# A change to a kernel

A Trainium2 kernel in raw Bass. Each change is traced through the code before it is run; then its result is given, and at the end why.

## The inputs

From the reference program:

~~~python
D_MODEL = 1024
BATCH = 1
SEQ = 512
DEPTH = 1
N_HEADS_A = 8
HEAD_DIM_A = 64
N_IDX_HEADS = 16
IDX_DIM = 64
TOPK_MAX = 256
N_HEADS_B = 8
QK_NOPE_DIM = 64
QK_ROPE_DIM = 32
V_DIM_B = 64
Q_LORA = 384
KV_LORA = 256
D_MIX = N_HEADS_A * HEAD_DIM_A + N_HEADS_B * V_DIM_B
D_FF = 2816
ROPE_THETA = 10000.0
EPS = 1e-6
Q_BLOCK = 128
PROJ_SIZES = (
    N_HEADS_A * HEAD_DIM_A,
    HEAD_DIM_A,
    HEAD_DIM_A,
    N_IDX_HEADS * IDX_DIM,
    IDX_DIM,
    N_IDX_HEADS,
    Q_LORA,
    KV_LORA,
    QK_ROPE_DIM,
)
D_PROJ = sum(PROJ_SIZES)
CTX_LEN = 256
GRID_W = 64
D_CONV = 1024
CONV_W = 3
N_Q_HEADS = 8
N_KV_HEADS = 2
HEAD_DIM = 128
GROUP = N_Q_HEADS // N_KV_HEADS
N_MOD = 9
Q_W = N_Q_HEADS * HEAD_DIM
KV_W = N_KV_HEADS * HEAD_DIM
PIECE_WIDTHS = (D_CONV, D_CONV, D_CONV, Q_W, KV_W, KV_W, 2 * D_MODEL)
D_IN = int(sum(PIECE_WIDTHS))
SPLITS = tuple(int(s) for s in np.cumsum(PIECE_WIDTHS)[:-1])
_drawn_inputs = setup_inputs
def setup_inputs(seed=0):
    out = dict(first_inputs(seed))
    for name, value in second_inputs(seed + 1).items():
        if name != "x":
            out[name + "_2"] = value
    return out
def setup_inputs(seed=0):
    import zlib
    import numpy as np
    out = dict(_drawn_inputs(seed))
    spreads = {}
    factors = {'g_q_lat': 5.279,
     'g_kv_lat': 3.717,
     'ctx_2': 8.0,
     'c_ctx_2': 3.475,
     'b_mod_2': 2.702,
     'norm1_g_2': 3.57,
     'norm3_g_2': 3.589,
     'q_norm_g_2': 8.0,
     'k_norm_g_2': 8.0}
    for name, (base, spread) in spreads.items():
        noise = np.random.default_rng([zlib.crc32(name.encode()), seed]).standard_normal(out[name].shape)
        drawn = base * np.exp(spread * noise) if base else spread * noise
        out[name] = __import__('jax').numpy.asarray(drawn.astype(out[name].dtype))
    for name, factor in factors.items():
        out[name] = (out[name] * factor).astype(out[name].dtype)
    return out
~~~

## The kernel

This version passes the check below. Parts that the changes do not touch are left out, as marked.

~~~python
import concourse.bass as bass
from concourse import mybir
from contextlib import ExitStack
P = 128
F32 = mybir.dt.float32
F32R = mybir.dt.float32r
ACT = mybir.ActivationFunctionType
ALU = mybir.AluOpType
AX = mybir.AxisListType
ds = bass.ds
T, TC, D, DFF = 512, 256, 1024, 2816
KD = D // P
# ... lines 13 to 16 left out
NMOD = 9
# ... lines 18 to 28 left out
for _name, _n in (("g_ffn1", 8), ("g_mix", 8), ("g_ffn2", 8), ("g_final", 8), ("g_q_lat", 3), ("g_kv_lat", 2),
                  ("norm1", 8), ("norm2", 8), ("norm3", 8), ("final", 8), ("q_norm", 1), ("k_norm", 1),
                  ("b_mod", NMOD * KD), ("conv", 24), ("c", 8), ("c_ctx", 8)):
    VEC[_name] = (_at, _n)
    _at += _n
NVEC = _at
class Count:
    def __init__(self, sem):
        self.sem, self.n, self.turn = sem, 0, 0
    def inc(self, ins):
        self.n += 1
        return ins.then_inc(self.sem, 1)
    def settle(self, eng, ins):
        self.inc(ins)
        eng.wait_ge(self.sem, self.turn + self.n)
def build(nc, inp, out):
    ctx = ExitStack()
    with ctx:
        def sb(name, shape, dt=F32, st=ctx):
            return st.enter_context(nc.sbuf_tensor(name, shape, dt))
        def sem(name):
            return ctx.enter_context(nc.semaphore(name))
# ... lines 51 to 56 left out
        ident, ones = sb("ident", [P, P]), sb("ones", [P, P])
        vecs = sb("vecs", [P, NVEC])
# ... lines 59 to 61 left out
        RB = sb("RB", [P, T])
        CV2 = sb("CV2", [P, KD, 2])
        MOD = sb("MOD", [P, NMOD * KD, 2])
# ... lines 65 to 71 left out
        MW = [sb(f"MW{s}", [P, KD, P], F32, ff) for s in range(2)]
# ... lines 73 to 90 left out
        TA = sb("TA", [P, 2, T], F32, early)
# ... lines 92 to 106 left out
        QT = sb("QT", [P, HC, T], F32, a2)
        KT = sb("KT", [P, KVC, TK], F32, a2)
        V2 = sb("V2", [P, TK // P, KVC * P], F32, a2)
        PT2 = sb("PT2", [P, TK // P, 4, P], F32, a2)
        TX = sb("TX", [P, 2, T], F32, a2)
        PX = sb("PX", [P, P], F32, a2)
        a2.close()
        PS = ctx.enter_context(nc.psum_tensor("PS", [P, 8 * 512], F32))
        B = [PS[:, i * 512:(i + 1) * 512] for i in range(8)]
        G, U, CG, CU = (B[0], B[2]), (B[1], B[3]), (B[4], B[6]), (B[5], B[7])
        w_loaded = [sem(f"w_loaded{s}") for s in range(2)]
        w_hi, w_lo = sem("w_hi"), sem("w_lo")
        pe_done = sem("pe_done")
        psum_free = sem("psum_free")
        h_split = sem("h_split")
        gate_done = sem("gate_done")
# ... lines 123 to 128 stand in the diff
        rope_y, rope_mm, rope_out = sem("rope_y"), sem("rope_mm"), sem("rope_out")
        lat_out = sem("lat_out")
        a_loaded = sem("a_loaded")
        ix_mm, ix_relu, ix_acc = sem("ix_mm"), sem("ix_relu"), sem("ix_acc")
        v_zero, v_mm, v_out = sem("v_zero"), sem("v_mm"), sem("v_out")
        pj_mm, pj_y, pj_sw, pj_out = sem("pj_mm"), sem("pj_y"), sem("pj_sw"), sem("pj_out")
        at_s, at_m, at_e, at_r, at_t, at_c = (sem(f"at_{c}") for c in "smertc")
        at_v, at_h, at_o = sem("at_v"), sem("at_h"), sem("at_o")
        conv_s = sem("conv_s")
        y_split, y_part = sem("y_split"), sem("y_part")
        ga_done = sem("ga_done")
        hn_sq, hn_mm, hn_rms, hn_z, hn_sw, hn_out = (sem(f"hn_{c}") for c in ("sq", "mm", "rms", "z", "sw", "out"))
        b_loaded = sem("b_loaded")
        v2_mm, v2_out = sem("v2_mm"), sem("v2_out")
        at2_s, at2_m, at2_e, at2_r, at2_t, at2_c = (sem(f"at2_{c}") for c in "smertc")
        at2_v, at2_h, at2_o = sem("at2_v"), sem("at2_h"), sem("at2_o")
        mix_s = sem("mix_s")
        ctx_loaded, ctx_tp, ctx_out = sem("ctx_loaded"), sem("ctx_tp"), sem("ctx_out")
        act_s, dve_s, pool_s, c2_s = sem("act_s"), sem("dve_s"), sem("pool_s"), sem("c2_s")
        out_s = sem("out_s")
        def vec(name, k=0):
            return vecs[:, VEC[name][0] + k:VEC[name][0] + k + 1]
# ... lines 151 to 155 left out
            return [(plan(c), plan(KD // 2)) for c in CHUNKS]
        def loaded(b0, u, i=0):
            return i * 32 + 16 * sum(dmas[(b0 + u) % 2:b0 + u + 1:2])
        ffn1 = plan_ffn()
        w_in_b = [plan(1, 4 if j == 4 else 1 if j == 9 else 2) for j in range(10)][0]
        v_b, pj_b = plan(1), plan(2, 3)
        wo_b = plan(KD // 2)
        ffn2 = plan_ffn()
        ffn3 = plan_ffn()
        conv_b, bg_b, gc_b, ga_b = plan(KD), plan(KD // 2), plan(KD), plan(KD // 2)
        q_b, k_b, v2_b = plan(HC // 2), plan(1), plan(1)
        ba_b, wo2_b = plan(KD // 2), plan(KD // 2)
        ffn4 = plan_ffn()
        NB = len(dmas)
        NF = DFF // P
        G0 = {"ffn1": 0, "ffn2": NF, "ffn3": 2 * NF, "conv": 3 * NF, "gc": 3 * NF + KD, "ffn4": 3 * NF + 2 * KD}
# ... lines 172 to 177 stand in the diff
        HALVED = ((2, 0), (2, 1), (8, 0))
        block = ctx.enter_context(nc.Block())
        def stage(eng, b0, n, straight=False):
            lead = n if straight else 2 if b0 == 0 else 0
            for j in range(lead):
                yield b0 + j, j, (b0 + j) % 2, (loaded(b0, j + 1) if b0 + j + 1 < len(dmas) else None)
            if lead < n:
                with eng.Fori(0, (n - lead) // 2) as i:
                    for u in range(lead, lead + 2):
                        yield i * 2 + (b0 + u), i * 2 + u, (b0 + u) % 2, i * 32 + loaded(b0, u + 1)
        def after(b, n):
            return None if isinstance(b, int) and b + n < 1 else b + n
        def wait(eng, s, value):
            if value is not None:
                eng.wait_ge(s, value)
# ... lines 193 to 204 left out
        def items_of(n):
            found = []
            for half, t in enumerate(W_IN_TILES[2 * n:2 * n + 2]):
# ... lines 208 to 215 left out
        COPIED = [[h for h, t in enumerate(W_IN_TILES[2 * n:2 * n + 2]) if t[0] != "lat"] for n in range(10)]
# ... lines 217 to 252 left out
        norm2 = Norm(x_src, KD, T, lambda k: vec("g_ffn2", k), n_dst,
                     ready=lambda k: (psum_free, wo_b + k // 2 + 1))
# ... lines 255 to 259 left out
        def modulated(which, src, tok, dst, ready):
            i, v = MODULATED[which][1] - 1, MODULATED[which][2]
            return Norm(src, KD, tok, lambda k: GS[:, which, k:k + 1], dst,
                        shift=lambda k: MOD[:, i * KD + k, v:v + 1], ready=ready)
# ... lines 264 to 272 left out
        def hn_of(b):
            return [i for i, h in enumerate(HN) if h[0] == b]
        def hn_waves(b):
            return [hn_of(b)[w:w + 2] for w in range(0, len(hn_of(b)), 2)]
        def hn_bank(i):
            b, other, half, tok = HN[i][:4]
            return (G, U)[half][(b + other) % 2][:, 0:tok]
        UNITS2 = [(g, q, e) for g in range(KVC) for q in range(NT) for e in range(4)]
        @block.sync
        def _(sp):
            sp.dma_start(XIN[:, :, :], inp["x"][0].rearrange("(t p) d -> p t d", p=P)).then_inc(x_loaded, 16)
            for dst, src in ((ident, "ident"), (vecs, "vecs")):
                sp.dma_start(dst[:, :], inp[src]).then_inc(c_loaded, 16)
            def weights(w, k0, kn, c0, n):
                return w[k0 * P:(k0 + kn) * P, :].rearrange("(k p) n -> p k n", p=P)[:, :, ds(c0, n)]
            def mods(b0, j, s, m0):
                if m0 is None:
                    return
# ... lines 291 to 297 stand in the diff
                for b, j, s, _ in stage(sp, b0, n):
                    wait(sp, w_lo, after(b, -1))
                    raw = RAW[s][:, :].rearrange("p (h k c) -> p h k c", h=2, k=KD)
                    sp.dma_start(raw[:, 0], weights(wg, 0, KD, j * P + cg, P)).then_inc(w_loaded[s], 16)
                    sp.dma_start(raw[:, 1], weights(wu, 0, KD, j * P + cu, P)).then_inc(w_loaded[s], 16)
                    mods(b0, j, s, m0)
            def pairs(b0, n, w, k0, kn, c0, straight=False, m0=None):
                for b, j, s, _ in stage(sp, b0, n, straight):
                    wait(sp, w_lo, after(b, -1))
                    raw = RAW[s][:, 0:kn * 2 * P].rearrange("p (k c) -> p k c", k=kn)
                    h = kn // 2
                    sp.dma_start(raw[:, 0:h], weights(w, k0, h, j * (2 * P) + c0, 2 * P)).then_inc(w_loaded[s], 16)
                    sp.dma_start(raw[:, h:kn], weights(w, k0 + h, kn - h, j * (2 * P) + c0, 2 * P))\
                        .then_inc(w_loaded[s], 16)
                    mods(b0, j, s, m0)
            def ffn(stages, wg, cg, wu, cu, wd, last=False, m0=None):
                k0 = 0
                for c, (kn, (bg, bd)) in enumerate(zip(CHUNKS, stages)):
                    gate_up(bg, kn, wg, cg + k0 * P, wu, cu + k0 * P, m0)
                    m1 = None if m0 is None else m0 + kn
                    pairs(bd, KD // 2, wd, k0, kn, 0, last and c == 2, m1)
                    m0 = None if m0 is None else m1 + KD // 2
                    k0 += kn
            ffn(ffn1, inp["w1_gate"][0], 0, inp["w1_up"][0], 0, inp["w1_down"][0], m0=M0["ffn1"])
            w_in, w_uq, w_ukv = inp["w_in"][0], inp["w_uq"][0], inp["w_ukv"][0]
            for n in range(10):
                b = w_in_b + n
                s = b % 2
                sp.wait_ge(w_lo, b - 1)
                raw = RAW[s][:, :].rearrange("p (h k c) -> p h k c", h=2, k=KD)
                for half, (name, j, c) in enumerate(W_IN_TILES[2 * n:2 * n + 2]):
                    for c0, width, at in (MISC if name == "misc" else ((c, P, 0),)):
                        sp.dma_start(raw[:, half, :, at:at + width],
# ... lines 331 to 336 stand in the diff
            s = v_b % 2
            sp.wait_ge(w_lo, v_b - 1)
            for k in range(2):
                sp.dma_start(RAW[s][:, k * 512:(k + 1) * 512].rearrange("p (h c) -> p h c", h=HB),
                             w_ukv[k * P:(k + 1) * P].rearrange("p (h c) -> p h c", h=HB)[:, :, 64:128])\
                    .then_inc(w_loaded[s], 16)
            for n in range(2):
                b = pj_b + n
                s = b % 2
                sp.wait_ge(w_lo, b - 1)
                sp.dma_start(RAW[s][:, 0:1152].rearrange("p (k c) -> p k c", k=3),
                             w_uq[:, n * 384:(n + 1) * 384].rearrange("(k p) n -> p k n", p=P)).then_inc(w_loaded[s], 16)
                for k in range(2):
                    sp.dma_start(RAW[s][:, 1152 + k * 256:1408 + k * 256].rearrange("p (h c) -> p h c", h=4),
                                 w_ukv[k * P:(k + 1) * P].rearrange("p (h c) -> p h c", h=HB)[:, 4 * n:4 * n + 4, 0:64])\
                        .then_inc(w_loaded[s], 16)
            pairs(wo_b, KD // 2, inp["w_out"][0], 0, KD, 0, m0=M0["wo"])
# ... lines 354 to 359 stand in the diff
            pairs(bg_b, KD // 2, w_in2, 0, KD, 0)
            gate_up(gc_b, KD, w_in2, 4608, inp["w_branch_conv_2"][0], 0)
            pairs(ga_b, KD // 2, w_in2, 0, KD, 4608 + D)
            sp.wait_ge(pe_done, ga_b)
            sp.dma_start(TX[:, :, :], inp["rope128"]).then_inc(b_loaded, 16)
            sp.dma_start(PX[:, :], inp["perms"][:, 0, :]).then_inc(b_loaded, 16)
            pairs(q_b, HC // 2, w_in2, 0, KD, 3072)
            pairs(k_b, 1, w_in2, 0, KD, 4096, True)
            pairs(v2_b, 1, w_in2, 0, KD, 4352, True)
            pairs(ba_b, KD // 2, inp["w_branch_attn_2"][0], 0, KD, 0)
            pairs(wo2_b, KD // 2, inp["w_out_2"][0], 0, KD, 0)
            ffn(ffn4, w2, 0, w2, DFF, inp["ffn2_w_out_2"][0], True)
            sp.wait_ge(tp_out, 32 * 2)
            sp.dma_start(out[0].rearrange("(t p) d -> p t d", p=P), XIN[:, :, :]).then_inc(out_s, 16)
            sp.wait_ge(out_s, 16)
        @block.tensor
        def _(pe):
# ... lines 377 to 381 left out
            def norm(m, banks_free):
                for k in range(m.n):
                    if k == 0:
                        wait(pe, psum_free, banks_free)
                    pe.wait_ge(norm_sq, m.base + k + 1)
                    pe.matmul(B[7][:, 0:m.tok], ones[:, :], SA[:, k % 2, 0:m.tok],
                              start=k == 0, stop=k == m.n - 1).then_inc(norm_mm, 1)
            def begin(b):
                pe.wait_ge(w_lo, b + 1)
                wait(pe, psum_free, after(b, -1))
            def tile(outs, wt, xs, kn, ready=None):
                for k in range(kn):
                    if ready is not None:
                        pe.wait_ge(ready[0], ready[1] + k + 1)
                    wh, wl = wt(k)
                    for o, (xh, xl) in zip(outs, xs):
                        pe.matmul(o, wh, xh(k), start=k == 0, stop=False)
                        pe.matmul(o, wh, xl(k), start=False, stop=False)
                    for o, (xh, xl) in zip(outs, xs):
                        last = pe.matmul(o, wl, xh(k), start=False, stop=k == kn - 1)
                return last
            def part(h, l, a, b):
                return (lambda k: h[:, k, a:b]), (lambda k: l[:, k, a:b])
            def mods(b0, j, s, m0):
# ... lines 406 to 415 stand in the diff
                    begin(b)
                    for half in range(2):
                        def wt(k):
                            c = (half * KD + k) * P
                            return WH[s][:, c:c + P], WL[s][:, c:c + P]
                        if half and xu:
# ... lines 422 to 430 stand in the diff
                    for half in range(2):
                        def wt(k):
# ... lines 433 to 441 stand in the diff
            XCS = XS + [part(NH, NL, T, T + TC)]
            HS = [part(HH, HL, 0, T)]
            HCS = HS + [part(HH, HL, T, T + TC)]
            def ffn(stages, m, h0, xs, hs, banks, last=False, m0=None):
                for c, (kn, (bg, bd)) in enumerate(zip(CHUNKS, stages)):
                    gate_up(bg, kn, xs, banks, (norm_lo, m.low) if c == 0 else None, m0)
                    m1 = None if m0 is None else m0 + kn
                    pairs(bd, KD // 2, hs, banks, kn, (h_split, h0), last and c == 2, m1)
                    m0 = None if m0 is None else m1 + KD // 2
                    h0 += kn
            pe.wait_ge(c_loaded, 32)
            pe.wait_ge(x_loaded, 16)
# ... lines 454 to 460 stand in the diff
                for i, (kind, half, _) in enumerate(ITEMS[n], ITEM0[n]):
                    y = COPY0[n] + COPIED[n].index(half)
                    src = SA[:, y % 2, 0:T]
                    pe.wait_ge(rope_y, y + 1)
                    if i >= 2:
                        pe.wait_ge(rope_out, i - 1)
                    o = B[4 + i % 2]
                    if kind in ("wi", "va"):
                        for t in range(NT):
                            last = pe.transpose(o[:, t * P:(t + 1) * P], src[:, t * P:(t + 1) * P], ident[:, :])
                    else:
                        if kind == "twice":
                            pe.matmul(B[6 + i % 2][:, :], PERM[:, 1, :], src, start=True, stop=True)
                        p = {"rope": 0, "twice": 2, "kr": 3}[kind]
                        last = pe.matmul(o[:, :], PERM[:, p, :], src, start=True, stop=True)
# ... lines 476 to 590 left out
            pairs(wo_b, KD // 2, XS, xb, KD, m0=M0["wo"])
            norm(norm2, ffn2[0][0])
            ffn(ffn2, norm2, H0["ffn2"], XS, HS, xb, m0=M0["ffn2"])
# ... lines 594 to 603 left out
            ffn(ffn3, norm_c1, H0["ffn3"], XCS, HCS, xcb)
# ... lines 605 to 607 left out
            gate_up(conv_b, KD, XS, xb, (norm_lo, norm_x2.low))
            pairs(bg_b, KD // 2, XS, xb, KD)
            gate_up(gc_b, KD, XS, xb, None, xu=[part(YH, YL, 0, T)], ready_u=(y_split, 0))
            pairs(ga_b, KD // 2, XS, xb, KD)
            def head_sums(b):
                for i in hn_of(b):
# ... lines 614 to 617 left out
                    pe.matmul(B[4 + i % 2][:, 0:tok], ones[:, :], SA[:, i % 2, 0:tok], start=True, stop=True)\
# ... lines 619 to 709 left out
            ffn(ffn4, norm_x3, H0["ffn4"], XS, HS, xb, True)
# ... lines 711 to 714 left out
        def _(act):
            def split(s, at, b):
                act.wait_ge(w_loaded[1 - s], at)
                wait(act, pe_done, after(b, 0))
                act.activation(WH[1 - s][:, :], RAW[1 - s][:, :], ACT.Copy).then_inc(w_hi, 1)
            def norm(m):
                for k in range(m.n):
                    act.wait_ge(*m.ready(k))
                    if k >= 2:
                        act.wait_ge(norm_mm, m.base + k - 1)
                    act.activation(SA[:, k % 2, 0:m.tok], m.src(k), ACT.Square).then_inc(norm_sq, 1)
                act.wait_ge(norm_mm, m.base + m.n)
                act.activation(RB[:, 0:m.tok], B[7][:, 0:m.tok], ACT.Sqrt, bias=eps[:, :],
                               scale=1.0 / (m.n * P)).then_inc(norm_rms, 1)
                if m.dst:
                    for k in range(m.n):
                        act.wait_ge(norm_x, m.base + k + 1)
                        act.activation(m.dst(k)[0], VA[:, k % 2, 0:m.tok], ACT.Copy).then_inc(norm_hi, 1)
            def mods(b0, j, s, m0):
                if m0 is None:
# ... lines 735 to 751 stand in the diff
                        split(s, at, b)
                    mods(b0, j, s, m0)
            def ffn(stages, tok, last=False, m0=None):
                for c, (kn, (bg, bd)) in enumerate(zip(CHUNKS, stages)):
                    gate_up(bg, kn, tok, m0)
                    m1 = None if m0 is None else m0 + kn
                    only_split(bd, KD // 2, last and c == 2, m1)
                    m0 = None if m0 is None else m1 + KD // 2
            act.wait_ge(w_loaded[0], loaded(0, 0))
            act.activation(WH[0][:, :], RAW[0][:, :], ACT.Copy).then_inc(w_hi, 1)
            act.wait_ge(c2_s, 2)
            act.wait_ge(c_loaded, 32)
            for v, name in enumerate(("c", "c_ctx")):
                last = act.activation(CV2[:, :, v], vecs[:, VEC[name][0]:VEC[name][0] + KD], ACT.Silu)
            last.then_inc(act_s, 1)
            norm(norm1)
            ffn(ffn1, T, m0=M0["ffn1"])
            norm(norm_mix)
            for n in range(10):
                b = w_in_b + n
                split(b % 2, loaded(b, 1), b)
                for i, half in enumerate(COPIED[n], COPY0[n]):
# ... lines 774 to 778 left out
                    act.activation(SA[:, i % 2, 0:T], (G, U)[half][b % 2][:, :], ACT.Copy).then_inc(rope_y, 1)
# ... lines 780 to 790 left out
            def project(n):
                b = pj_b + n
                split(b % 2, loaded(b, 1), b)
                for i in range(4):
# ... lines 795 to 797 left out
                    act.activation(SF[0:96, (i % 2) * T:(i % 2 + 1) * T], B[6][0:96, :], ACT.Copy).then_inc(pj_y, 1)
# ... lines 799 to 804 left out
            def turned(u):
# ... lines 806 to 810 left out
                act.activation(pt_of(u), B[2 + u % 2][:, 0:keys].rearrange("p (s q) -> p s q", q=P), ACT.Copy)\
                    .then_inc(at_c, 1)
            def heads(g):
# ... lines 814 to 816 left out
                act.activation(o, i, ACT.Copy).then_inc(at_h, 1)
# ... lines 818 to 827 left out
            only_split(wo_b, KD // 2, m0=M0["wo"])
            norm(norm2)
            ffn(ffn2, T, m0=M0["ffn2"])
# ... lines 831 to 836 left out
            gate_up(conv_b, KD, T, func=ACT.Copy)
            only_split(bg_b, KD // 2)
            gate_up(gc_b, KD, T, func=ACT.Sigmoid)
            for b, j, s, at in stage(act, ga_b, KD // 2):
                split(s, at, b)
                act.wait_ge(pe_done, b + 1)
                for half in range(2):
                    o = GA[:, ds(j * 2 + half, 1), :].rearrange("p a t -> p (a t)")
# ... lines 845 to 867 left out
            def turned2(u):
                n = u // 4
                for x in range(2):
# ... lines 871 to 873 left out
                    act.activation(PT2[:, 3 * x:3 * x + 3, u % 4, :],
                                   B[4 + (2 * u + x) % 3][:, 0:3 * P].rearrange("p (t q) -> p t q", q=P),
                                   ACT.Copy).then_inc(at2_c, 1)
            def heads2(n):
                act.wait_ge(at2_v, n + 1)
                g, q = n // NT, n % NT
                act.activation(NH[:, g * 4:g * 4 + 4, q * P:(q + 1) * P],
                               B[7][:, :].rearrange("p (h q) -> p h q", h=4), ACT.Copy).then_inc(at2_h, 1)
# ... lines 882 to 895 left out
        def _(dve):
            own = Count(dve_s)
# ... lines 898 to 901 left out
            def norm(m):
                dve.wait_ge(norm_rms, m.no + 1)
                own.settle(dve, dve.reciprocal(RB[:, 0:m.tok], RB[:, 0:m.tok]))
                def low(k):
                    dve.wait_ge(norm_hi, m.low + k + 1)
                    h, l = m.dst(k)
                    dve.tensor_tensor(l, VA[:, k % 2, 0:m.tok], h.bitcast(F32), ALU.subtract).then_inc(norm_lo, 1)
                for k in range(m.n):
                    if m.dst and k >= 2:
                        dve.wait_ge(norm_lo, m.low + k - 1)
                    o = VA[:, k % 2, 0:m.tok] if m.dst else m.src(k)
                    ins = dve.scalar_tensor_tensor(out=o, in0=m.src(k), scalar=m.gain(k), in1=RB[:, 0:m.tok],
                                                   op0=ALU.mult, op1=ALU.mult)
                    if m.shift:
                        own.settle(dve, ins)
                        ins = dve.tensor_scalar(o, o, m.shift(k), None, ALU.add)
                    ins.then_inc(norm_x, 1)
                    if m.dst and k:
# ... lines 920 to 935 stand in the diff
                    dve.wait_ge(psum_free, b)
                    for half, bank in enumerate((G, U)):
                        if tok > T:
                            o = CX[:, ds(j * 2 + half, 1), :].rearrange("p a t -> p (a t)")
                            dve.scalar_tensor_tensor(out=o, in0=(CG, CU)[half][s][:, 0:tok - T],
                                                     scalar=by_ctx(j * 2 + half), in1=o, op0=ALU.mult, op1=ALU.add)
                        o = X[:, ds(j * 2 + half, 1), :].rearrange("p a t -> p (a t)")
                        last = dve.scalar_tensor_tensor(out=o, in0=bank[s][:, :], scalar=by(j * 2 + half), in1=o,
# ... lines 944 to 953 stand in the diff
                    dve.wait_ge(tp_done, no * 32 + t + 1)
                    dve.tensor_copy(dst_of(t), B[t % 4][:, 0:P]).then_inc(tp_out, 1)
            dve.memset(ones[:, :], 1.0).then_inc(c2_s, 1)
            dve.wait_ge(c2_s, 1)
            dve.memset(eps[:, :], EPS).then_inc(c2_s, 1)
            dve.wait_ge(c_loaded, 32)
            dve.wait_ge(w_hi, 1)
# ... lines 961 to 966 stand in the diff
            own.settle(dve, dve.memset(VAP[:, :, :, :], 0.0))
            for n in range(10):
                b = w_in_b + n
                s = b % 2
                split(s, b)
                dve.wait_ge(pe_done, b + 1)
                for i, half in enumerate(COPIED[n], COPY0[n]):
                    dve.wait_ge(rope_y, i + 1)
                for kind, half, _ in ITEMS[n]:
                    y = (G, U)[half][s]
                    if kind == "rope":
                        own.settle(dve, dve.tensor_tensor(VA[:, half, 0:T], y[:, :], TA[:, 0, :], ALU.mult))
                    if kind == "kr":
                        own.settle(dve, dve.tensor_tensor(KPE[64:96, :], y[64:96, :], TB[64:96, 0, :], ALU.mult))
                for half, t in enumerate(W_IN_TILES[2 * n:2 * n + 2]):
                    if t[0] == "lat":
                        own.settle(dve, dve.tensor_copy(CQ[:, t[1], :], (G, U)[half][s][:, :]))
                        dve.sem_inc(lat_out, 1)
                dve.sem_inc(psum_free, 1)
                for i, (kind, half, dst) in enumerate(ITEMS[n], ITEM0[n]):
# ... lines 987 to 990 left out
                    if kind == "wi":
                        ins = dve.tensor_scalar(WI[:, :, :], turned[:, :, 96:96 + IDX_HEADS],
                                                float(IDX_HEADS * 64) ** -0.5, None, ALU.mult)
# ... lines 994 to 996 left out
                    else:
                        r, tab = (slice(64, 96), TB) if kind == "kr" else (slice(0, P), TA)
                        if kind == "twice":
                            own.settle(dve, dve.tensor_tensor(VA[:, half, 0:T], B[6 + i % 2][:, :], TA[:, 0, :], ALU.mult))
                        own.settle(dve, dve.tensor_tensor(RB[r, :], o[r, :], tab[r, 1, :], ALU.mult))
                        a, d = (KPE[r, :], KPE[r, :]) if kind == "kr" else (VA[r, half, 0:T], dst)
                        ins = dve.tensor_tensor(d, a, RB[r, :], ALU.add)
# ... lines 1004 to 1008 left out
            for q in range(1, NT):
                keys = (q + 1) * P
                acc = BIAS[:, q - 1, 0:keys]
                for h in range(IDX_HEADS):
# ... lines 1013 to 1015 left out
                    dve.scalar_tensor_tensor(out=acc, in0=SA[:, n % 2, 0:keys], scalar=WI[:, q, h:h + 1],
                                             in1=acc if h else CM[:, (NT - 1 - q) * P:T],
                                             op0=ALU.mult, op1=ALU.add).then_inc(ix_acc, 1)
                    n += 1
            def select():
                for q in range(1, NT):
                    acc = BIAS[:, q - 1, 0:(q + 1) * P]
                    for r in range(TOPK // 8):
                        own.settle(dve, dve.max(M8[:, :], acc))
                        own.settle(dve, dve.match_replace(acc, M8[:, :], acc, 3 * NEG * 1e7))
                        yield
                    own.settle(dve, dve.tensor_scalar(acc, acc, 2 * NEG * 1e7, NEG, ALU.is_gt, ALU.mult))
# ... lines 1028 to 1038 left out
            for i in range(4):
                own.settle(dve, dve.tensor_copy(KB[64:96, i, :], KPE[64:96, :]))
            def project(n):
                b = pj_b + n
                split(b % 2, b)
                for i in range(4):
                    dve.wait_ge(pj_mm, 4 * n + i + 1)
                    dve.wait_ge(pj_y, 4 * n + i + 1)
                    own.settle(dve, dve.tensor_tensor(RB[0:96, :], B[6][0:96, :], TB[0:96, 0, :], ALU.mult))
                    dve.tensor_copy(KB[0:64, i, :], B[7][0:64, :])
                    dve.wait_ge(pj_sw, 4 * n + i + 1)
                    own.settle(dve, dve.tensor_tensor(QB[0:96, i, :], B[4][0:96, :], TB[0:96, 1, :], ALU.mult))
                    dve.tensor_tensor(QB[0:96, i, :], QB[0:96, i, :], RB[0:96, :], ALU.add).then_inc(pj_out, 1)
                    dve.wait_ge(pj_out, 4 * n + i + 1)
                dve.sem_inc(psum_free, 1)
            def masked(u):
# ... lines 1055 to 1062 left out
                own.settle(dve, dve.tensor_tensor_reduce(out=p_slot(u)[:, 0:keys], in0=B[u % 2][:, 0:keys], in1=bias,
                                                         scale=scale, scalar=3 * NEG * 1e7, op0=ALU.add, op1=ALU.max,
                                                         accum_out=nm))
                dve.tensor_scalar(nm, nm, -1.0, None, ALU.mult).then_inc(at_m, 1)
            def normalised(u):
# ... lines 1068 to 1070 left out
                own.settle(dve, dve.reciprocal(d, d))
                p = p_slot(u)[:, 0:keys]
                dve.tensor_scalar(p, p, d, None, ALU.mult).then_inc(at_r, 1)
# ... lines 1074 to 1077 left out
            selection = select()
            for u in range(-AHEAD, len(UNITS)):
                if u >= 0:
                    normalised(u)
                if u + AHEAD in (0, 16):
                    project((u + AHEAD) // 16)
                if u + AHEAD == 32:
                    for _ in selection:
                        pass
                if u + AHEAD < len(UNITS):
                    masked(u + AHEAD)
                if u >= 0:
                    if u % PER_GROUP == 1 and u > 1:
                        heads(u // PER_GROUP - 1)
                    if u < 32:
                        next(selection, None)
# ... lines 1094 to 1106 stand in the diff
                                                 op1=ALU.mult))
            for n, (i, v) in enumerate(HALVED):
                own.settle(dve, dve.tensor_scalar(HG[:, n, :], MOD[:, i * KD:(i + 1) * KD, v], 0.5, None, ALU.mult))
            norm(norm_final)
            for t in range(2 * KD):
                dve.wait_ge(ctx_tp, t + 1)
                dve.tensor_copy(CX[:, t % KD, (t // KD) * P:(t // KD + 1) * P], B[t % 4][:, 0:P]).then_inc(ctx_out, 1)
            dve.wait_ge(norm_x, norm_final.base + KD)
            norm(norm_x1)
            norm(norm_c1)
            ffn(ffn3, T + TC, "ffn3", lambda t: HG[:, 0, ds(t, 1)], lambda t: HG[:, 1, ds(t, 1)])
            norm(norm_x2)
            norm(norm_c2)
            dve.wait_ge(norm_lo, norm_c2.low + KD)
            dve.memset(VA[:, :, 0:T + 2], 0.0).then_inc(conv_s, 1)
            for b, j, s, at in stage(dve, conv_b, KD):
                split(s, b)
                dve.wait_ge(gate_done, j + (G0["conv"] + 1))
                dve.wait_ge(conv_s, j * 3 + 1)
                dve.tensor_tensor(VA[:, s, 1:T + 1], SA[:, s, 0:T], U[s][:, :], ALU.mult).then_inc(psum_free, 1)
                dve.wait_ge(psum_free, b + 1)
                o = M[:, ds(j, 1), :].rearrange("p a t -> p (a t)")
                for tap in range(3):
                    w = vecs[:, ds(j + (VEC["conv"][0] + tap * KD), 1)]
                    src = VA[:, s, tap:tap + T]
                    if tap == 0:
                        dve.tensor_scalar(o, src, w, None, ALU.mult).then_inc(conv_s, 1)
                    else:
                        dve.wait_ge(conv_s, j * 3 + (tap + 1))
                        dve.scalar_tensor_tensor(out=o, in0=src, scalar=w, in1=o, op0=ALU.mult, op1=ALU.add)\
                            .then_inc(conv_s, 1)
            dve.wait_ge(conv_s, 3 * KD + 1)
            for b, j, s, at in stage(dve, bg_b, KD // 2, True):
# ... lines 1140 to 1143 left out
                for half in range(2):
                    last = dve.tensor_tensor(VA[:, half, 0:T], (G, U)[half][s][:, :], M[:, 2 * j + half, :], ALU.mult)
                last.then_inc(psum_free, 1)
            dve.wait_ge(psum_free, gc_b)
            for b, j, s, at in stage(dve, gc_b, KD):
                split(s, b)
                dve.wait_ge(gate_done, j + (G0["gc"] + 1))
                dve.wait_ge(pe_done, b + 1)
                dve.tensor_tensor(M[:, ds(j, 1), :].rearrange("p a t -> p (a t)"), SA[:, s, 0:T], U[s][:, :],
                                  ALU.mult).then_inc(psum_free, 1)
# ... lines 1154 to 1158 left out
            for b in range(q_b, k_b + 1):
                split(b % 2, b)
                for wave in hn_waves(b):
                    for i in wave:
                        tok = HN[i][3]
                        dve.wait_ge(hn_rms, i + 1)
                        own.settle(dve, dve.reciprocal(SA[:, i % 2, 0:tok], SA[:, i % 2, 0:tok]))
# ... lines 1166 to 1168 left out
                        dve.scalar_tensor_tensor(out=o, in0=hn_bank(i), scalar=vec(HN[i][4]), in1=SA[:, i % 2, 0:tok],
                                                 op0=ALU.mult, op1=ALU.mult).then_inc(hn_z, 1)
# ... lines 1171 to 1173 left out
                    for i in wave:
                        if HN[i][3] == T:
                            own.settle(dve, dve.tensor_tensor(RB[:, :], VA[:, i % 2, 0:T], TX[:, 0, :], ALU.mult))
                            dve.wait_ge(hn_sw, i + 1)
                            own.settle(dve, dve.tensor_tensor(HN[i][5], B[6 + i % 2], TX[:, 1, :], ALU.mult))
                            own.settle(dve, dve.tensor_tensor(HN[i][5], HN[i][5], RB[:, :], ALU.add))
# ... lines 1180 to 1186 left out
            def maximum2(u):
# ... lines 1188 to 1191 left out
                own.settle(dve, dve.tensor_reduce(nm, PS[:, (u % 2) * 1024:(u % 2) * 1024 + TK], AX.X, ALU.max,
                                                  negate=True))
                dve.tensor_scalar(nm, nm, float(P) ** -0.5, None, ALU.mult).then_inc(at2_m, 1)
            def normalised2(u):
                d = stat(DEN, u)
                dve.wait_ge(at2_e, u + 1)
                own.settle(dve, dve.reciprocal(d, d))
                p = p_slot2(u)
                dve.tensor_scalar(p, p, d, None, ALU.mult).then_inc(at2_r, 1)
# ... lines 1201 to 1214 left out
            for b, j, s, at in stage(dve, ba_b, KD // 2, True):
# ... lines 1216 to 1219 left out
                for half in range(2):
                    own.inc(dve.tensor_tensor(VA[:, half, 0:T], (G, U)[half][s][:, :], GA[:, 2 * j + half, :], ALU.mult))
                for half in range(2):
                    dve.wait_ge(dve_s, own.n)
                    last = dve.tensor_tensor(VA[:, half, 0:T], VA[:, half, 0:T], M[:, 2 * j + half, :], ALU.add)
                last.then_inc(psum_free, 1)
            down(wo2_b, T, lambda t: mod(5, t, 0), None)
            norm(norm_x3)
            ffn(ffn4, T, "ffn4", lambda t: HG[:, 2, ds(t, 1)], None, True)
# ... lines 1229 to 1231 left out
        def _(pool):
            def hidden(b0, n, tok, g0):
                for b, j, s, _ in stage(pool, b0, n):
                    pool.wait_ge(psum_free, b + 1)
                    h = HH[:, ds(j, 1), 0:tok].rearrange("p a t -> p (a t)")
                    l = HL[:, ds(j, 1), 0:tok].rearrange("p a t -> p (a t)")
                    pool.tensor_copy(h, VA[:, s, 0:tok]).then_inc(pool_s, 1)
                    pool.wait_ge(pool_s, j + (g0 + 1))
                    pool.tensor_tensor(l, VA[:, s, 0:tok], h.bitcast(F32), ALU.subtract).then_inc(h_split, 1)
            def ffn(stages, tok, g0):
                for kn, (bg, bd) in zip(CHUNKS, stages):
                    hidden(bg, kn, tok, g0)
                    g0 += kn
            def branch(b0, h_to, l_to, y0):
                for b, j, s, _ in stage(pool, b0, KD // 2, True):
# ... lines 1247 to 1256 left out
            ffn(ffn2, T, H0["ffn2"])
            ffn(ffn3, T + TC, H0["ffn3"])
            branch(bg_b, YH, YL, 0)
            branch(ba_b, MH, ML, KD)
            ffn(ffn4, T, H0["ffn4"])
# ... lines 1262 to 1304 left out
def kernel(**inputs):
# ... lines 1306 to 1310 left out
    given["vecs"] = _vectors(inputs)
# ... lines 1312 to 1320 left out
~~~

## The check

Each version is built for the chip and then run in the instruction-level simulator with its race detector on. The run must end, and the outputs must be finite and agree with the reference within bounds. A version can fail by a data race, a semaphore race, a deadlock, NaN or inf, wrong values, a read of memory that it has not written, or a refusal by the build. The simulator fills memory that was never written with NaN and refuses most reads of bytes that still belong to an earlier tile.

## Change 1, to the kernel above

~~~diff
--- before.py
+++ after.py
@@ -123,6 +123,7 @@
         norm_sq, norm_mm, norm_rms = sem("norm_sq"), sem("norm_mm"), sem("norm_rms")
         norm_x, norm_hi, norm_lo = sem("norm_x"), sem("norm_hi"), sem("norm_lo")
         mod_loaded = [sem(f"mod_loaded{s}") for s in range(2)]
+        mod_s = sem("mod_s")
         mod_done, mod_out = sem("mod_done"), sem("mod_out")
         x_loaded, c_loaded = sem("x_loaded"), sem("c_loaded")
         tp_done, tp_out = sem("tp_done"), sem("tp_out")
@@ -172,6 +173,10 @@
         H0 = {"ffn1": 0, "ffn2": NF, "ffn3": 2 * NF, "ffn4": 3 * NF}
         M0 = {"ffn1": 0, "wo": NF + 12, "ffn2": NF + 12 + KD // 2}
         assert M0["ffn2"] + NF + 12 == NMOD * KD
+        NCTX = 5 * KD
+        MACC = RB[:, :].rearrange("p (t v c) -> p t v c", t=2, v=2)
+        def vectors(m0):
+            return 2 if m0 < NCTX else 1
         def mod(i, k, v):
             return MOD[:, ds(k + i * KD, 1), v:v + 1].rearrange("p a b -> p (a b)")
         MODULATED = (("norm1", 1, 0), ("norm1", 1, 1), ("norm2", 4, 0), ("norm2", 4, 1), ("norm3", 7, 0))
@@ -291,7 +296,8 @@
                 t = (s + b0) % 2
                 if m0 == M0["wo"]:
                     sp.wait_ge(at_o, NG)
-                wait(sp, mod_done, after(j + m0, -1))
+                if not (isinstance(j, int) and j + m0 < 2):
+                    sp.wait_ge(mod_s, j * KD + KD * (m0 - 1))
                 sp.dma_start(MW[t][:, :, :], weights(inp["w_mod_2"][0], 0, KD, j * P + m0 * P, P))\
                     .then_inc(mod_loaded[t], 16)
             def gate_up(b0, n, wg, cg, wu, cu, m0=None):
@@ -331,6 +337,7 @@
                                      w_in[:, c0:c0 + width].rearrange("(k p) n -> p k n", p=P)).then_inc(w_loaded[s], 16)
                 if n == 0:
                     sp.wait_ge(pe_done, w_in_b)
+                    sp.wait_ge(mod_s, KD * M0["wo"])
                     for dst, src in ((TA, "rope64"), (TB, "rope96"), (PERM, "perms")):
                         sp.dma_start(dst[:, :, :], inp[src]).then_inc(a_loaded, 16)
                     sp.dma_start(CM[:, :], inp["causal"]).then_inc(a_loaded, 16)
@@ -354,6 +361,7 @@
             ffn(ffn2, inp["w2_gate"][0], 0, inp["w2_up"][0], 0, inp["w2_down"][0], m0=M0["ffn2"])
             w1, w2, w_in2 = inp["ffn1_w_in_2"][0], inp["ffn2_w_in_2"][0], inp["w_in_2"][0]
             sp.wait_ge(pe_done, ffn3[0][0])
+            sp.wait_ge(mod_s, KD * NMOD * KD)
             sp.dma_start(XIN[:, 0:2, :], inp["ctx_2"][0].rearrange("(t p) d -> p t d", p=P)).then_inc(ctx_loaded, 16)
             ffn(ffn3, w1, 0, w1, DFF, inp["ffn1_w_out_2"][0])
             gate_up(conv_b, KD, w_in2, D, w_in2, 2 * D)
@@ -406,10 +414,10 @@
                 if m0 is None:
                     return
                 t = (s + b0) % 2
-                pe.wait_ge(mod_loaded[t], j * 8 + (8 * (m0 - t) + 16))
+                pe.wait_ge(mod_s, j * KD + KD * (m0 + 1))
                 wait(pe, mod_out, after(j + m0, -1))
-                for k in range(KD):
-                    last = pe.matmul(B[4 + t][:, 0:2], MW[t][:, k, :], CV2[:, k, :], start=k == 0, stop=k == KD - 1)
+                for v in range(vectors(m0)):
+                    last = pe.matmul(B[4 + t][:, v:v + 1], MACC[:, t, v, :], ones[:, 0:1], start=True, stop=True)
                 last.then_inc(mod_done, 1)
             def gate_up(b0, n, xs, banks, ready, m0=None, xu=None, ready_u=None):
                 for b, j, s, _ in stage(pe, b0, n):
@@ -422,9 +430,8 @@
                             last = tile(banks[half][s], wt, xu, KD, ready_u)
                         else:
                             last = tile(banks[half][s], wt, xs, KD, ready)
-                        if half == 0:
-                            mods(b0, j, s, m0)
                     last.then_inc(pe_done, 1)
+                    mods(b0, j, s, m0)
             def pairs(b0, n, xs, banks, kn, ready=None, straight=False, m0=None):
                 for b, j, s, _ in stage(pe, b0, n, straight):
                     begin(b)
@@ -433,9 +440,8 @@
                             c = (k * 2 + half) * P
                             return WH[s][:, c:c + P], WL[s][:, c:c + P]
                         last = tile(banks[half][s], wt, xs, kn, ready)
-                        if half == 0:
-                            mods(b0, j, s, m0)
                     last.then_inc(pe_done, 1)
+                    mods(b0, j, s, m0)
             xb = [[[G[s][:, :]] for s in range(2)], [[U[s][:, :]] for s in range(2)]]
             xcb = [[[G[s][:, :], CG[s][:, 0:TC]] for s in range(2)], [[U[s][:, :], CU[s][:, 0:TC]] for s in range(2)]]
             XS = [part(NH, NL, 0, T)]
@@ -454,7 +460,6 @@
             pe.wait_ge(c2_s, 2)
             transposes(lambda t: XIN[:, t // KD, (t % KD) * P:(t % KD + 1) * P], 0, None)
             norm(norm1, None)
-            pe.wait_ge(act_s, 1)
             ffn(ffn1, norm1, H0["ffn1"], XS, HS, xb, m0=M0["ffn1"])
             norm(norm_mix, w_in_b)
             def items(n):
@@ -735,17 +740,18 @@
                     return
                 t = (s + b0) % 2
                 act.wait_ge(mod_done, j + (m0 + 1))
-                act.activation(MOD[:, ds(j + m0, 1), :].rearrange("p a b -> p (a b)"), B[4 + t][:, 0:2], ACT.Copy)\
+                nv = vectors(m0)
+                act.activation(MOD[:, ds(j + m0, 1), 0:nv].rearrange("p a b -> p (a b)"), B[4 + t][:, 0:nv], ACT.Copy)\
                     .then_inc(mod_out, 1)
             def gate_up(b0, n, tok, m0=None, func=ACT.Silu):
                 for b, j, s, at in stage(act, b0, n):
                     split(s, at, b)
-                    mods(b0, j, s, m0)
                     act.wait_ge(pe_done, b + 1)
                     wait(act, psum_free, after(b, -1))
                     if tok > T:
                         act.activation(SA[:, s, T:tok], CG[s][:, 0:tok - T], func)
                     act.activation(SA[:, s, 0:T], G[s][:, :], func).then_inc(gate_done, 1)
+                    mods(b0, j, s, m0)
             def only_split(b0, n, straight=False, m0=None):
                 for b, j, s, at in stage(act, b0, n, straight):
                     if at is not None:
@@ -920,16 +926,35 @@
                         low(k - 1)
                 if m.dst:
                     low(m.n - 1)
-            def gate_up(b0, n, tok, g0, h0):
+            def mods(b0, j, s, m0):
+                if m0 is None:
+                    return
+                t = (s + b0) % 2
+                dve.wait_ge(mod_loaded[t], j * 8 + (8 * (m0 - t) + 16))
+                wait(dve, mod_done, after(j + m0, -1))
+                for k in range(KD):
+                    if k:
+                        dve.wait_ge(mod_s, j * KD + (KD * m0 + k))
+                    for v in range(vectors(m0)):
+                        o = MACC[:, t, v, :]
+                        if k:
+                            last = dve.scalar_tensor_tensor(out=o, in0=MW[t][:, k, :], scalar=CV2[:, k, v:v + 1],
+                                                            in1=o, op0=ALU.mult, op1=ALU.add)
+                        else:
+                            last = dve.tensor_scalar(o, MW[t][:, k, :], CV2[:, k, v:v + 1], None, ALU.mult)
+                    last.then_inc(mod_s, 1)
+            def gate_up(b0, n, tok, g0, h0, m0=None):
                 for b, j, s, at in stage(dve, b0, n):
+                    mods(b0, j, s, m0)
                     split(s, b)
                     dve.wait_ge(gate_done, j + (g0 + 1))
                     wait(dve, h_split, after(j + h0, -1))
                     if tok > T:
                         dve.tensor_tensor(VA[:, s, T:tok], SA[:, s, T:tok], CU[s][:, 0:tok - T], ALU.mult)
                     dve.tensor_tensor(VA[:, s, 0:T], SA[:, s, 0:T], U[s][:, :], ALU.mult).then_inc(psum_free, 1)
-            def down(b0, tok, by, by_ctx, straight=False):
+            def down(b0, tok, by, by_ctx, straight=False, m0=None):
                 for b, j, s, at in stage(dve, b0, KD // 2, straight):
+                    mods(b0, j, s, m0)
                     if at is not None:
                         split(s, b)
                     dve.wait_ge(pe_done, b + 1)
@@ -944,10 +969,12 @@
                                                         op0=ALU.mult, op1=ALU.add)
                     last.then_inc(psum_free, 1)
             def ffn(stages, tok, name, by, by_ctx=None, last=False):
-                g0, h0 = G0[name], H0[name]
+                g0, h0, m0 = G0[name], H0[name], M0.get(name)
                 for c, (kn, (bg, bd)) in enumerate(zip(CHUNKS, stages)):
-                    gate_up(bg, kn, tok, g0, h0)
-                    down(bd, tok, by, by_ctx, last and c == 2)
+                    gate_up(bg, kn, tok, g0, h0, m0)
+                    m1 = None if m0 is None else m0 + kn
+                    down(bd, tok, by, by_ctx, last and c == 2, m1)
+                    m0 = None if m0 is None else m1 + KD // 2
                     g0, h0 = g0 + kn, h0 + kn
             def transposed(no, dst_of):
                 for t in range(32):
@@ -961,6 +988,7 @@
             dve.tensor_tensor(WL[0][:, :], RAW[0][:, :], WH[0][:, :].bitcast(F32), ALU.subtract).then_inc(w_lo, 1)
             transposed(0, lambda t: X[:, t % KD, (t // KD) * P:(t // KD + 1) * P])
             norm(norm1)
+            dve.wait_ge(act_s, 1)
             ffn(ffn1, T, "ffn1", lambda t: 0.5)
             norm(norm_mix)
             dve.wait_ge(a_loaded, 64)
@@ -1094,13 +1122,13 @@
                         if u % 2:
                             next(selection, None)
             heads(NG - 1)
-            down(wo_b, T, lambda t: 1.0, None)
+            down(wo_b, T, lambda t: 1.0, None, m0=M0["wo"])
             norm(norm2)
             ffn(ffn2, T, "ffn2", lambda t: 0.5)
             dve.wait_ge(mod_out, NMOD * KD)
             c = VEC["b_mod"][0]
-            for v in range(2):
-                own.settle(dve, dve.tensor_tensor(MOD[:, :, v], MOD[:, :, v], vecs[:, c:c + NMOD * KD], ALU.add))
+            for v, n in enumerate((NMOD * KD, NCTX)):
+                own.settle(dve, dve.tensor_tensor(MOD[:, 0:n, v], MOD[:, 0:n, v], vecs[:, c:c + n], ALU.add))
             for n, (name, i, v) in enumerate(MODULATED):
                 own.inc(dve.scalar_tensor_tensor(out=GS[:, n, :], in0=MOD[:, i * KD:(i + 1) * KD, v], scalar=1.0,
                                                  in1=vecs[:, VEC[name][0]:VEC[name][0] + KD], op0=ALU.add,
~~~

### Trace

1. Hunks in order.
- New semaphore `mod_s`.
- `NCTX = 40`. `MACC` is `RB` [128, 512] seen as (t 2, v 2, c 128). `vectors(m0)` gives 2 or 1.
- SP: MW reloads wait on `mod_s` instead of `mod_done`. New `mod_s` waits stand before the TA/TB/PERM/CM loads and before the second XIN load.
- PE: `mods` waits on `mod_s`, multiplies `MACC` by `ones[:, 0:1]` into B[4+t], and moves behind `pe_done`. The `act_s` wait goes.
- ACT: copies `0:nv` columns into MOD; in `gate_up` it moves behind `gate_done`.
- DVE: new `mods` at the head of `gate_up` and `down`, an `act_s` wait, `m0` threaded through `ffn` and `down(wo_b)`, and the bias add cut to 40 tiles for v = 1.

2. Shapes and arithmetic. 2*2*128 = 512 fills RB exactly. DVE forms, per partition p and column c, the sum over k of MW[p,k,c]*CV2[p,k,v]. The matmul contracts p against ones, so column v of B[4+t] gets the full 1024-term product, as the eight removed matmuls did. MACC and ones are both F32; M = 128, N = 1. `CV2[:, k, v:v+1]` is a [P,1] SBUF scalar, and MW, CV2 and MACC are all SBUF from partition 0, so the operands are legal and share a quadrant.

3. Does the second `start=True` in one bank destroy column 0? By the Trainium skill's PSUM page, `first_mm` clears bits and not data, and nothing accumulates onto column 0 afterwards. Both columns are intact when `mod_done` rises, since matmuls complete in program order.

4. Count of `mod_s`. Each tile m = m0 + j adds one per k, so 8 per tile. PE waits for 8j + 8(m0+1) = 8(m+1): tile 0 gives 8, tile 17 gives 144, tile 71 gives 576. Inside tile 17, k = 1 waits for 137, which is k = 0's increment. With v = 2 only the last instruction of a pair increments; VectorE is strict FIFO, so the v = 0 write precedes it. The next k reads each `o` only behind that wait. Only DVE increments this semaphore.

5. MW slots. t = (s+b0)%2 = j%2. `M0["ffn1"]` is 0 and `M0["wo"]` = 22+12 = 34. `M0["ffn2"]` = 38. The CHUNKS line is left out, but the carried-over `mod_loaded` formula relies on even stage starts. It gives 16 for tiles 0 and 1, 32 for tile 2. SP reloads tile m after `mod_s` >= 8(m-1), meaning all DVE reads of tile m-2 have finished. Static j + m0 of 0 and 1 skip it; symbolic j in the first stage begins at 2 and waits for 8. One load per slot is therefore in flight.

6. MACC slots. Before writing tile m, DVE waits `mod_done` >= m-1, so PE has read tile m-2. Tile 2 waits for 1; tile 36 waits for 35. B[4+t] is guarded likewise by `mod_out` >= m-1, so ACT has copied tile m-2.

7. RB also serves the norms. Could ACT's Sqrt in norm_mix overwrite MACC before PE reads tile 33? ACT's `only_split` runs `mods` on its last tile, with `mod_done` >= 34, ahead of `norm(norm_mix)`. The same holds at tile 37 before norm2 and tile 71 before norm_final. In reverse, DVE's first MACC write after norm1 or norm2 follows `low(m.n - 1)`, whose `norm_hi` wait implies the last `norm_x`, hence every RB read is complete. At tile 34 the earlier RB users printed are DVE's `project` steps, each closed by its `pj_out` wait.

8. CV2 is now read by DVE only. ACT's Silu pair ends in `act_s`, and `dve.wait_ge(act_s, 1)` stands before ffn1. ACT issues that Silu before norm1, so DVE's `act_s` wait cannot block it. `ones` is written by DVE and PE has `c2_s` >= 2.

9. Region reuse. The removed PE reads of MW used to be covered by `pe_done`; DVE reads are not. The TA group now waits for 8*34 = 272, exactly ffn1's total, and the ctx load for 8*72 = 576. For wo, SP still waits `at_o` before MW is loaded; DVE needs that load, and PE needs DVE's `mod_s`, so the protection of B[4] against attention leftovers survives the chain. ACT has seen `mod_done` before it writes any reused space, and that implies DVE's MW reads are over.

10. Is there a cycle through the moved mods? Take tile b, m.
- DVE needs MW m, issued by SP after weights b and after DVE's tile m-2. It also needs `mod_done` of m-2, which PE gives after tile b-2 and DVE's earlier work.
- DVE then splits b+1: weights b+1 need only `w_lo` >= b and SP's finished step b.
- PE tile b needs the split from DVE's previous iteration; its mods need DVE's head of iteration b.
- ACT waits for `mod_done` m+1 only after its split of b+1 and, in gate_up, after `gate_done`. In `down`, PE tile b needs `psum_free` >= b-1, given by DVE iteration b-2.
- At b = 0 SP issues weights 0, MW 0, weights 1, MW 1, then waits for `w_lo` 1 and `mod_s` 8. DVE makes the first split before the transposes, then mods 0.
Every edge points to earlier work.

11. Context columns. v = 1 is needed by MODULATED rows with i = 1 and 4, their shifts 0 and 3, and HALVED (2,1): tiles below 40. Does `vectors(m0)`, taken at the stage start, miss tiles 38 and 39? The stage starts at 38 < 40 and uses 2 vectors throughout, so they are covered. If its length is 8, tiles 40 to 45 get a spare column. The bias add touches 0:40 for v = 1, all written. Other v = 1 readers are in left-out lines; printed ones stay below 40.

12. PE's mods after `pe_done` write B[4], B[5], while ACT and DVE read G and U in B[0..3], so there is no bank collision. ffn3's use of CG in B[4] follows norms fed by ACT after its last MOD copy. The extra symbolic waits in DVE loops use the same form as existing ones; the Trainium skill does not say how many registers they cost.

13. Weighing. No printed line yields a race, stale read or cycle. The riskiest new access is MACC inside RB, closed by ACT's `mod_done` wait before each Sqrt and by `low(m.n - 1)` on DVE. The remaining doubt is left-out users of RB and build limits in the larger loops. The version is forecast to pass.

Verdict before the run: it passes the check (chance of passing: 84 in 100).

### Result

The version passed the check.

## Why change 1 passed

A near version failed with a data race:

~~~text
RaceCondition: Single-core race (core 0)
WRITE(TA) without proper synchronization with prior op READ(MW1) which is DVE instruction #660, but this WRITE is only synchronized with DVE instructions through #655. The current op is SDMA packets on HWDGE queue of SP (qSPDynamicHW) engines 0,1,2,3,4,5,6,7,8,9,10,11,12,13,14,15 (#107 on engine 0).
[cut]
~~~

From that version to this one:

~~~diff
--- before.py
+++ after.py
@@ -338,4 +338,5 @@
                 if n == 0:
                     sp.wait_ge(pe_done, w_in_b)
+                    sp.wait_ge(mod_s, KD * M0["wo"])
                     for dst, src in ((TA, "rope64"), (TB, "rope96"), (PERM, "perms")):
                         sp.dma_start(dst[:, :, :], inp[src]).then_inc(a_loaded, 16)
@@ -361,4 +362,5 @@
             w1, w2, w_in2 = inp["ffn1_w_in_2"][0], inp["ffn2_w_in_2"][0], inp["w_in_2"][0]
             sp.wait_ge(pe_done, ffn3[0][0])
+            sp.wait_ge(mod_s, KD * NMOD * KD)
             sp.dma_start(XIN[:, 0:2, :], inp["ctx_2"][0].rearrange("(t p) d -> p t d", p=P)).then_inc(ctx_loaded, 16)
             ffn(ffn3, w1, 0, w1, DFF, inp["ffn1_w_out_2"][0])
@@ -944,6 +946,6 @@
             def gate_up(b0, n, tok, g0, h0, m0=None):
                 for b, j, s, at in stage(dve, b0, n):
+                    mods(b0, j, s, m0)
                     split(s, b)
-                    mods(b0, j, s, m0)
                     dve.wait_ge(gate_done, j + (g0 + 1))
                     wait(dve, h_split, after(j + h0, -1))
@@ -953,7 +955,7 @@
             def down(b0, tok, by, by_ctx, straight=False, m0=None):
                 for b, j, s, at in stage(dve, b0, KD // 2, straight):
+                    mods(b0, j, s, m0)
                     if at is not None:
                         split(s, b)
-                    mods(b0, j, s, m0)
                     dve.wait_ge(pe_done, b + 1)
                     dve.wait_ge(psum_free, b)
~~~

It could most easily have broken where the buffers of the modulation weights are reused. In the kernel before the change PE read `MW`, and its matmuls stood before `last.then_inc(pe_done, 1)`, so `sp.wait_ge(pe_done, w_in_b)` also covered those reads.

The change lets DVE read `MW` instead. The last ffn1 tile is 33, in slot 1. Its DVE reads can still be open when `pe_done` reaches `w_in_b`, because PE now runs `mods` after that increment and nothing PE waits for there includes tile 33's sums.

The added `sp.wait_ge(mod_s, KD * M0["wo"])` asks for 8 * 34 = 272, which is all eight increments of each of ffn1's 34 tiles. Only then may SP load `TA`.

The near version lacked that line. It also lacked the `mod_s` wait before the `ctx_2` load and ran DVE's `mods` after `split`; by the code, neither of these bears on the reported pair, since `pe_done` at `w_in_b` needs no split from tile 33's iteration in either order. Its run reports WRITE(TA) against READ(MW1) by DVE instruction #660, with the write synchronized only through #655. The message names the pair. That #660 belongs to tile 33 is likely.

The rule comes from the code and the message: an overlay's new writer must be ordered after the reads of the engine that now reads the old bytes. The Trainium skill's account of independent engines joined only by semaphores agrees.

The trace in hindsight. The forecast was right. Step 9 decided it: it saw that `pe_done` covered the removed PE reads but not DVE's, and it closed the gap with 8*34 = 272. The near version's message confirms that this was the real risk.

Step 7's list is incomplete: besides `project`, the printed rope items of the `w_in` stage on DVE also write and read `RB` before tile 34. The pass settles, for this check, the doubts in step 13 about unseen users of `RB` and the build limits of the larger loops. It also shows that the build accepts the extra waits of step 12, though not how many registers they cost. Step 5 leaned on the left-out `CHUNKS` line for even stage starts, and step 11's spare columns on an assumed stage length of 8. Step 10's hand trace of waits is borne out by a run that ended. Behaviour on a chip was not run.

To carry over. When a buffer's reads move from one engine to another, list every later load into space that overlays it. Check that each waits on the new reader's last increment, or on one that implies it, since the old reader's semaphore may no longer cover those reads.
